# A change to a kernel

A Trainium2 kernel in raw Bass. Each change is traced through the code before it is run; then its result is given, and at the end why.

## The inputs

From the reference program:

~~~python
D_MODEL = 1024
BATCH = 1
SEQ = 1024
DEPTH = 1
DEC_BATCH = 1
DEC_SEQ = 64
PAST_LEN = 128
CHUNK = 64
SB_HEADS = 8
SB_HEAD_DIM = 128
SB_WIDTH = SB_HEADS * SB_HEAD_DIM
Q_BLOCK = 128
HG_HEADS = 8
HG_KEY_DIM = 128
HG_VAL_DIM = 128
HG_KEY_WIDTH = HG_HEADS * HG_KEY_DIM
HG_VAL_WIDTH = HG_HEADS * HG_VAL_DIM
HG_BLOCK = CHUNK // 4
LB_FLOOR = 1e-30
N_EXPERTS = 64
TOP_K = 8
N_GROUPS = 8
TOPK_GROUPS = 4
D_EXPERT = 256
D_SHARED = 256
ROUTE_SCALE = 2.5
EXPERT_BLOCK = 128
NEG_BIG = -1e9
ALPHA = (2 * DEPTH) ** 0.25
BETA = (8 * DEPTH) ** -0.25
LN_EPS = 1e-5
RMS_EPS = 1e-6
IN_SPLITS = (SB_WIDTH, SB_WIDTH, SB_WIDTH, HG_KEY_WIDTH, HG_KEY_WIDTH, HG_VAL_WIDTH, HG_VAL_WIDTH, D_MODEL, D_MODEL)
IN_WIDTH = sum(IN_SPLITS)
kernel_name = "stickbreak_hgrn2_moe_deepnorm_stream"
F32 = jnp.float32
_drawn_inputs = setup_inputs
def setup_inputs(seed: int = 0) -> dict:
    key = jax.random.key(seed)
    ks = jax.random.split(key, 24)
    def nrm(k, shape, scale):
        return jax.random.normal(k, shape, F32) * scale
    col_scale = jnp.asarray(np.concatenate(
        [np.full((s,), BETA if i in (2, 5) else 1.0, np.float32) for i, s in enumerate(IN_SPLITS)]))
    return {
        "x_prompt": nrm(ks[0], (BATCH, SEQ, D_MODEL), 1.0),
        "x_sample": nrm(ks[1], (DEC_BATCH, DEC_SEQ, D_MODEL), 1.0),
        "cache_sb_k": nrm(ks[2], (DEPTH, DEC_BATCH, PAST_LEN, SB_HEADS, SB_HEAD_DIM), 1.0),
        "cache_sb_v": nrm(ks[3], (DEPTH, DEC_BATCH, PAST_LEN, SB_HEADS, SB_HEAD_DIM), BETA),
        "state_hgrn": nrm(ks[4], (DEPTH, DEC_BATCH, HG_HEADS, HG_KEY_DIM, HG_VAL_DIM), 0.5),
        "ln_in_g": 1.0 + nrm(ks[5], (D_MODEL,), 0.02),
        "ln_in_b": nrm(ks[6], (D_MODEL,), 0.02),
        "w_in": nrm(ks[7], (DEPTH, D_MODEL, IN_WIDTH), D_MODEL ** -0.5) * col_scale,
        "w_out": nrm(ks[8], (DEPTH, SB_WIDTH, D_MODEL), SB_WIDTH ** -0.5 * BETA),
        "hg_norm": 1.0 + nrm(ks[9], (DEPTH, HG_VAL_DIM), 0.02),
        "hg_lb_logits": nrm(ks[10], (DEPTH, HG_KEY_WIDTH), 0.1),
        "ln1_g": 1.0 + nrm(ks[11], (DEPTH, D_MODEL), 0.02),
        "ln1_b": nrm(ks[12], (DEPTH, D_MODEL), 0.02),
        "w_router": nrm(ks[13], (DEPTH, D_MODEL, N_EXPERTS), D_MODEL ** -0.5),
        "router_bias": nrm(ks[14], (DEPTH, N_EXPERTS), 0.01),
        "w_exp_gate": nrm(ks[15], (DEPTH, N_EXPERTS, D_MODEL, D_EXPERT), D_MODEL ** -0.5),
        "w_exp_up": nrm(ks[16], (DEPTH, N_EXPERTS, D_MODEL, D_EXPERT), D_MODEL ** -0.5),
        "w_exp_down": nrm(ks[17], (DEPTH, N_EXPERTS, D_EXPERT, D_MODEL), D_EXPERT ** -0.5 * BETA),
        "w_sh_gate": nrm(ks[18], (DEPTH, D_MODEL, D_SHARED), D_MODEL ** -0.5),
        "w_sh_up": nrm(ks[19], (DEPTH, D_MODEL, D_SHARED), D_MODEL ** -0.5),
        "w_sh_down": nrm(ks[20], (DEPTH, D_SHARED, D_MODEL), D_SHARED ** -0.5 * BETA),
        "ln2_g": 1.0 + nrm(ks[21], (DEPTH, D_MODEL), 0.02),
        "ln2_b": nrm(ks[22], (DEPTH, D_MODEL), 0.02),
    }
def setup_inputs(seed=0):
    import zlib
    import numpy as np
    out = dict(_drawn_inputs(seed))
    spreads = {}
    factors = {'cache_sb_k': 3.578, 'state_hgrn': 8.0, 'hg_norm': 3.02, 'ln2_g': 2.749, 'ln2_b': 2.828}
    for name, (base, spread) in spreads.items():
        noise = np.random.default_rng([zlib.crc32(name.encode()), seed]).standard_normal(out[name].shape)
        drawn = base * np.exp(spread * noise) if base else spread * noise
        out[name] = __import__('jax').numpy.asarray(drawn.astype(out[name].dtype))
    for name, factor in factors.items():
        out[name] = (out[name] * factor).astype(out[name].dtype)
    return out
~~~

## The kernel

This version passes the check below. Parts that the changes do not touch are left out, as marked.

~~~python
from contextlib import ExitStack
import concourse.bass as bass
import numpy as np
from concourse import mybir
F32 = mybir.dt.float32
I32 = mybir.dt.int32
U32 = mybir.dt.uint32
F32R = mybir.dt.float32r
ACT = mybir.ActivationFunctionType
ALU = mybir.AluOpType
AX = mybir.AxisListType
P = 128
D = 1024
KT = D // P
SEQ, DEC, PAST = 1024, 64, 128
T = SEQ + DEC
NT = (T + P - 1) // P
HEADS = 8
NE, NGRP, TOPG, TOPK = 64, 8, 4, 8
EPG = NE // NGRP
FE = 256
ROUTE_SCALE = 2.5
NEG_BIG = -1e9
ALPHA = 2.0 ** 0.25
LN_EPS, RMS_EPS = 1e-5, 1e-6
LB_FLOOR = 1e-30
SCALE = P ** -0.5
LN_SHIFT = 50
LN2 = float(np.log(2.0))
# ... lines 30 to 38 stand in the diff
PLACE_CAP = [next(cap for end, cap in RANK_CAPS if r < end) for r in range(NE)]
LEAST = min(PLACE_CAP)
OVB = max(min(n * -(-(T - LEAST) // P), (T * TOPK - n * (LEAST + 1)) // P + n) for n in range(1, NE + 1)
          if n * (LEAST + 1) <= T * TOPK)
SLOTS = NE * CAP + OVB * P
LEVELS = [1, 2, 4, 8, 16, 32, 64]
NL = len(LEVELS)
CHUNKS = [(0, 368), (368, 368), (736, 352)]
(C_SQ, C_SK, C_SV, C_HQ, C_HF, C_HI, C_HG, C_GS, C_GH) = range(0, 9 * D, D)
def rows(t):
    return P if t < NT - 1 else T - P * (NT - 1)
def absolute(dve, out, x):
    return dve.scalar_tensor_tensor(out=out, in0=x, scalar=-1.0, in1=x, op0=ALU.mult, op1=ALU.max)
class Chain:
    def __init__(self, eng, sem):
        self.eng, self.sem, self.n = eng, sem, 0
    def __call__(self, ins):
        self.n += 1
        ins.then_inc(self.sem, 1)
        self.eng.wait_ge(self.sem, self.n)
class Phase:
    def __init__(self, nc, names, software_dma=()):
        self.nc, self.stack = nc, ExitStack()
        self.sems = [self.stack.enter_context(nc.semaphore(n)) for n in names.split()]
        self.queued = [self.sems[names.split().index(n)] for n in software_dma]
# ... lines 64 to 95 left out
def build(nc, a, o):
    ctx = ExitStack()
    with ctx:
        def sb(name, shape, dt=F32):
            return ctx.enter_context(nc.sbuf_tensor(name, shape, dt))
# ... lines 101 to 109 left out
        before = sb("before", [P, P])
# ... lines 111 to 116 left out
        dest_d = dram("dest_d", [P, NT, TOPK], U32)
        picks_d = dram("picks_d", [P, NT, TOPK], U32)
        pairs_d = dram("pairs_d", [P, NT * TOPK * 2], U32)
        step_d, limit_d = dram("step_d", [P, NE]), dram("limit_d", [P, NE])
        def first_experts(stack, suffix):
            return [stack.enter_context(nc.sbuf_tensor(n + suffix, shape, dt)) for n, shape, dt in (
                ("wg", [P, 2, KT, FE], F32), ("wu", [P, 2, KT, FE], F32), ("wd", [P, 2, 2, D], F32), ("xg", [P, 2, GROUPS, D // 4], F32),
                ("tab", [P, NE, 2], U32), ("tabw", [P, NE, 2], F32), ("tb", [NE, CAP, 2], U32), ("tbf", [NE, CAP], F32),
# ... lines 125 to 140 left out
        with Phase(nc, " ".join((SHARED_SEMAPHORES, BRIDGE_SEMAPHORES, EXPERT_SEMAPHORES))) as (block, sems):
# ... lines 142 to 148 left out
            bufs = [wg, wu, wd, xg] + [c2.enter_context(nc.sbuf_tensor(n, shape, F32)) for n, shape in (
                ("sl", [P, 2 * CAP]), ("yo", [P, 2, 2, D]))]
# ... lines 151 to 154 left out
def constants(nc, ident, ones, before):
    with Phase(nc, "set_up") as (block, (set_up,)):
        @block.gpsimd
        def _(pool):
# ... lines 159 to 162 left out
            pool.affine_select(out=before[:, :], in_=before[:, :], compare_op=ALU.is_ge, fill=0.0, base=-1,
                               pattern=[[1, P]], channel_multiplier=-1).then_inc(set_up, 1)
            pool.affine_select(out=ident[:, :], in_=ident[:, :], compare_op=ALU.not_equal, fill=1.0, base=0,
                               pattern=[[-1, P]], channel_multiplier=1).then_inc(set_up, 1)
# ... lines 167 to 178 left out
COLUMNS = {"q": C_SQ, "k": C_SK, "v": C_SV, "hq": C_HQ, "hf": C_HF, "hi": C_HI, "hg": C_HG, "gs": C_GS, "gh": C_GH}
PARTS = [(0, 256), (256, 256), (512, 256), (768, 256), (SEQ, DEC)]
# ... lines 181 to 183 left out
def attention_units():
# ... lines 185 to 189 left out
    out.append((3, NT - 1, SEQ, DEC, 0, True, True, False))
    out.append((3, -1, SEQ, DEC, 0, False, False, True))
    return out
class MixerSteps:
    def __init__(self):
# ... lines 195 to 198 left out
        for h in range(HEADS):
# ... lines 200 to 205 left out
            todo = self.three("hg", h) + self.three("gh", h) + self.three("gs", h)
# ... lines 207 to 225 left out
    def next_head(self, h):
        return sum((self.three(k, h) for k in ("hq", "v", "q", "k", "V", "K")), []) + [("X", h, 0)]
# ... lines 228 to 245 left out
def mixer(nc, a, o, xn_d, st, xT, woh, wol, ps, ident, ones, before, trir, cap, masks, lbc, small, mT_d):
    S = MixerSteps()
# ... lines 248 to 251 left out
    base = 4
# ... lines 253 to 256 left out
    with ExitStack() as c:
        def sb(name, shape, dt=F32):
            return c.enter_context(nc.sbuf_tensor(name, shape, dt))
        w = c.enter_context(Weights(nc, "w_mix"))
        qT, kT, rT, bT, kh, tmp, lsa, hg, gh, gs, oT, osbT = (
            sb(n + "_m", [P, T]) for n in "qT kT rT bT kh tmp lsa hg gh gs oT osbT".split())
# ... lines 263 to 279 left out
        with Phase(nc, "arrived0 arrived1 rounded split mm_done act_read dve_read hn_in ck_in cv_in s_in v_out k_out s_out m_out "
# ... lines 281 to 304 left out
            def destination(kind, h, i):
# ... lines 306 to 308 left out
                if kind == "X":
# ... lines 310 to 313 left out
                return {"q": qT, "k": kT, "v": rT, "hf": bT, "hi": rT, "hg": hg, "gh": gh, "gs": gs, "N": rs}[kind][:, c0:c0 + cw]
            def source(n):
# ... lines 316 to 319 left out
                if kind == "X":
                    return ps[:, bank, 0:P]
                return ps[:, bank, 0:CHUNKS[i][1]]
            def room_for(eng, kind, h, seen):
# ... lines 324 to 332 left out
                if kind == "gs":
                    eng.wait_ge(m_out, 16 * h)
            @block.sync
            def _(sp):
# ... lines 337 to 355 left out
                def cache_keys_in(h):
                    if h:
                        sp.wait_ge(mm_done, S.at["X", h - 1, 0] + 1)
# ... lines 359 to 363 left out
                def merged_out(h):
                    sp.wait_ge(merged, h + 1 if h < HEADS - 1 else HEADS - 1 + len(CHUNKS))
                    sp.dma_start(mT_d[:, h, :], gs[:, :]).then_inc(m_out, 16)
# ... lines 367 to 395 left out
                for g in range(2, NG):
                    load(g)
                    h, i = (g - base) // 9, (g - base) % 9
                    if g >= base and i == 3:
# ... lines 400 to 408 left out
                    if g >= base and i == (5 if h + 1 < HEADS else 4) and h:
                        merged_out(h - 1)
                    if g >= base and i == 6 and h + 1 < HEADS:
# ... lines 412 to 427 left out
            def _(pe):
                def fill(span):
                    for n in range(*span):
# ... lines 431 to 450 left out
                        elif kind == "X":
# ... lines 452 to 461 left out
                def attention(h):
                    u0 = NU * h
                    def scores(n):
# ... lines 465 to 474 left out
                        if j < 0:
                            S.wait_evacuated(pe, read, "X", h, 1)
# ... lines 477 to 523 left out
                    for n in range(NU + 1):
                        if n + LEAD < NU:
                            scores(n + LEAD)
                        fill(S.attn[h][n])
# ... lines 528 to 533 left out
                def hgrn(h):
                    def products(cn):
                        j, c0, m, slot, xo = NT * h + cn, cn * P, rows(cn), cn // 2 % 2, cn % 2 * P
# ... lines 537 to 545 left out
                        for i in SLOT_LEVELS[cn // 2]:
                            xs = x[:, slot, i, xo:xo + m]
# ... lines 548 to 553 left out
                        pe.transpose(ps[:m, KE, 0:P], x[:, slot, NL, xo:xo + m], ident[:, :]).then_inc(ke_done, 1)
# ... lines 555 to 577 left out
                    fill(S.hgrn[h][0])
                    products(0)
                    for cn in range(NT):
                        if cn + 1 < NT:
                            products(cn + 1)
                        fill(S.hgrn[h][cn + 1])
# ... lines 584 to 593 left out
                for t in range(NT):
                    turn(t)
                    if t in (3, 4, 6, 7):
                        n = (3, 4, 6, 7).index(t)
                        fill((n, n + 1))
                fill((4, S.pre[1]))
# ... lines 600 to 602 left out
                fill(S.tail)
            @block.scalar
            def _(act):
                seen = set()
                rounded_next = base
# ... lines 608 to 697 left out
                def hgrn(h):
# ... lines 699 to 717 left out
                    act.activation(eb[:, 0:NT - 1], bT[:, P - 1:SEQ:P], ACT.Exp).then_inc(eb_done, 1)
# ... lines 719 to 725 left out
                    for cn in range(NT):
# ... lines 727 to 731 left out
                        if cn == 5:
# ... lines 733 to 735 left out
                            for kind in ("hg", "gh", "gs"):
# ... lines 737 to 739 left out
                            sigmoid(gs[:, :], gs[:, :])
                            log_set()
                        if cn in (3, 7, 8):
                            b, width = cn // 4 * 512 if cn < 8 else SEQ, DEC if cn == 8 else 512
# ... lines 744 to 791 left out
            def _(dve):
# ... lines 793 to 810 left out
                def last_gates():
                    dve.wait_ge(silu_done, 2 * HEADS)
                    dve.wait_ge(sg_done, 4 * HEADS)
                    dve.tensor_tensor(gs[:, :], gs[:, :], osbT[:, :], ALU.mult).then_inc(g_done, 1)
                    dve.tensor_tensor(gh[:, :], gh[:, :], hg[:, :], ALU.mult).then_inc(g_done, 1)
                def last_merge():
# ... lines 817 to 823 left out
                    for i, (c0, cw) in enumerate(CHUNKS):
# ... lines 825 to 829 left out
                        dve.tensor_tensor(gs[:, part], gs[:, part], gh[:, part], ALU.add).then_inc(merged, 1)
# ... lines 831 to 911 left out
                def hgrn(h):
                    def seg(ap, w_, hw, side):
                        return ap[:, 0:w_].rearrange("p (g u) -> p g u", u=2 * hw)[:, :, side * hw:side * hw + hw]
                    def diffs(p):
# ... lines 916 to 924 left out
                        for i in SLOT_LEVELS[p]:
                            hw = LEVELS[i]
                            mid = b.rearrange("p (g u) -> p g u", u=2 * hw)[:, :, hw - 1:hw].to_broadcast([P, cw // (2 * hw), hw])
# ... lines 928 to 932 left out
                        dve.tensor_tensor(x[:, e0, NL, 0:cw].rearrange("p (g u) -> p g u", u=u),
                                          bs[:, :, u - 1:u].to_broadcast([P, cw // u, u]), bs, ALU.subtract).then_inc(diff_done, 1)
                    def scores(cn):
# ... lines 936 to 945 left out
                        dve.tensor_reduce(aT[:m, j % 2, 0:m], pm[:m, j % 2, 0:s, 0:m].rearrange("p l t -> p t l"), AX.X,
# ... lines 947 to 1054 left out
            def _(pool):
                g = 0
                def split_due(done):
                    nonlocal g
                    while g < NG and (g < 2 or S.last[g - 2] <= done):
# ... lines 1060 to 1062 left out
                        if g < base:
                            pool.tensor_copy(w.high[:, g % 2, :, :], w.raw[:, g % 2, :, :]).then_inc(rounded, 1)
                            pool.wait_ge(rounded, g + 1)
                        else:
                            pool.wait_ge(high_ready, g - base + 1)
                        split_low(pool, w.low[:, g % 2, :, :], w.raw[:, g % 2, :, :], w.high[:, g % 2, :, :]).then_inc(split, 1)
                        g += 1
                def merge(h, i):
# ... lines 1071 to 1082 left out
                    if i == 2:
                        pool.wait_ge(u_raw, 3 * h + 3)
                        pool.tensor_tensor(gs[:, :], gs[:, :], gh[:, :], ALU.add).then_inc(merged, 1)
# ... lines 1086 to 1102 left out
                def hgrn(h):
# ... lines 1104 to 1124 left out
                    for cn in range(NT):
# ... lines 1126 to 1135 left out
                        if cn == 7:
# ... lines 1137 to 1142 left out
                            pool.tensor_tensor(gs[:, :], gs[:, :], osbT[:, :], ALU.mult).then_inc(g_done, 1)
# ... lines 1144 to 1150 left out
                def keep(ap, at, pattern, cm):
                    nonlocal n
                    pool.affine_select(out=ap, in_=ap, compare_op=ALU.is_ge, fill=0.0, base=at, pattern=pattern,
                                       channel_multiplier=cm).then_inc(built, 1)
# ... lines 1155 to 1180 left out
                    hgrn(h)
SHARED_SEMAPHORES = "kept yo0 yo1 xi0 xi1 stored0 stored1 y_left y_right x_clear tab_s early_in"
BRIDGE_SEMAPHORES = ("r_in par_in m_in0 m_in1 x_in0 x_in1 m_high m_low mm_done sum_done dve_s var_ready root_ready scaled y_ready t_done h_copied "
                     "r_done s_done chosen_done routed pos_done slot_read dest_done sent filled w_in g_done u_done sl_done h_done d_done pooled "
                     "cnt_done ranked ordered planned tb_in tb_f tbT_done")
EXPERT_SEMAPHORES = ("x_g_in0 x_g_in1 x_g_in2 x_u_in0 x_u_in1 x_u_in2 x_d_in0 x_d_in1 x_dh x_dl x_xt_done x_g_done x_u_done x_s_done x_h_s "
                     "x_h_high x_h_done x_d_done x_y_ready x_w_ready x_st0 x_st1 x_h2_clear x_y_merged x_ahead_in")
def bridge(nc, block, both, sems, a, ps, ident, ones, before, st, woh, wol, mT_d, xn_d, h2_d, ys_d, tok_d, plan_d, gates_d, only_d, dest_d,
           picks_d, pairs_d, step_d, limit_d, place, order, early):
    ewg, ewu, ewd, exg, tab, tabw, tb, tbf, twice, tabq = early
    FILL = SLOTS // P
    with ExitStack() as c:
        def sb(name, shape, dt=F32):
            return c.enter_context(nc.sbuf_tensor(name, shape, dt))
        mT = sb("mTo", [P, 2, HEADS, P])
        mh, ml = (sb(n, [P, 2, HEADS, P], F32R) for n in ("mTh", "mTl"))
        gcol, bcol = sb("gcol1", [P, D]), sb("bcol1", [P, D])
        y = sb("y1", [P, 2, D])
        xT = sb("h2T", [P, KT, T])
        wr, rb = sb("wr", [P, KT, NE]), sb("rb", [P, NE])
        wg, wu, wd = sb("swg", [P, KT, FE]), sb("swu", [P, KT, FE]), sb("swd", [P, 2, D])
        hT, sl, ys = sb("shT", [P, 2, T]), sb("ssl", [P, 2, 368]), sb("ys", [P, 2, D])
        gates, chosen = sb("gates", [P, NT, NE]), sb("chosen", [P, NT, NE])
        picks = sb("picks", [P, NT, TOPK], U32)
# ... lines 1205 to 1213 stand in the diff
        pairs = sb("pairs", [P, NT, TOPK, 2], U32)
        dest = sb("dest", [P, NT, TOPK], U32)
        num = sb("num", [P, 4, NE])
        quad, quarter = xT[:NE, 0, 0:GROUPS * P].rearrange("e (g q s) -> e g q s", g=GROUPS, q=4), sb("quarter", [P, 1])
        numi, rowi, rowf = sb("numi", [P, NE], I32), sb("rowi", [P, 1], I32), sb("rowf", [P, 1])
# ... lines 1219 to 1225 stand in the diff
        tie, key, more, fewer, room, limit = (hot[:, k, :] for k in range(6))
        OB, TB, RB, POS, G, U = (0, 1), 2, 4, 5, 6, 7
        NUM, BASE, STEP, _ = (num[:, k, :] for k in range(4))
        gu = [(f, ci) for ci in range(3) for f in range(2)]
        down = [(t, b) for t in range(NT) for b in range(2)]
        kept, yo0, yo1, xi0, _, stored0, stored1, y_left, y_right, x_clear, tab_s, early_in = both
        (r_in, par_in, m_in0, m_in1, x_in0, x_in1, m_high, m_low, mm_done, sum_done, dve_s, var_ready, root_ready,
         scaled, y_ready, t_done, h_copied, r_done, s_done, chosen_done, routed, pos_done, slot_read, dest_done, sent,
         filled, w_in, g_done, u_done, sl_done, h_done, d_done, pooled, cnt_done, ranked, ordered, planned,
         tb_in, tb_f, tbT_done) = sems
        x_in, m_in, stored, y_out = (x_in0, x_in1), (m_in0, m_in1), (stored0, stored1), (yo0, yo1)
        def cols(b):
            return slice(b * 512, (b + 1) * 512)
        @block.sync
        def _(sp):
            def m_load(t):
                m = rows(t)
                if t >= 2:
                    sp.wait_ge(m_low, t - 1)
                sp.dma_start(mT[:, t % 2, :, 0:m], mT_d[:, :, t * P:t * P + m]).then_inc(m_in[t % 2], 16)
            def x_load(t):
                m = rows(t)
                if t >= 2:
                    sp.wait_ge(stored[t % 2], 16 * (t // 2))
# ... lines 1250 to 1252 left out
            x_load(0)
            m_load(1)
            x_load(1)
            sp.dma_start(gcol[:, :], a["ln1_g"][0].partition_broadcast(P)).then_inc(par_in, 16)
            sp.dma_start(bcol[:, :], a["ln1_b"][0].partition_broadcast(P)).then_inc(par_in, 16)
            sp.dma_start(wr[:, :, :], a["w_router"][0].rearrange("(k p) n -> p k n", p=P)).then_inc(r_in, 16)
            sp.dma_start(rb[:, :], a["router_bias"][0].partition_broadcast(P)).then_inc(r_in, 16)
            sp.wait_ge(pooled, 4)
            sp.dma_start(tok_d.rearrange("(p n) o -> p (n o)", p=P), fill[:, :]).then_inc(filled, 16)
            for dst, n in ((wg, "w_sh_gate"), (wu, "w_sh_up"), (wd, "w_sh_down")):
                sp.dma_start(dst[:, :, :], a[n][0].rearrange("(k p) n -> p k n", p=P)).then_inc(w_in, 16)
            for t in range(NT):
                m = rows(t)
                if t + 2 < NT:
                    m_load(t + 2)
                sp.wait_ge(y_ready, t + 1)
                sp.dma_start(h2_d[t * P:t * P + m, :], y[:m, t % 2, :]).then_inc(stored[t % 2], 16)
                if t + 2 < NT:
                    x_load(t + 2)
            sp.wait_ge(mm_done, 2 * NT)
            for e in range(STATIC):
                for raw, n in ((ewg, "w_exp_gate"), (ewu, "w_exp_up")):
                    sp.dma_start(raw[:, e, :, :], a[n][0, e]).then_inc(early_in, 16)
                sp.dma_start(ewd[:, e, :, :], a["w_exp_down"][0, e].rearrange("(k p) n -> p k n", p=P)).then_inc(early_in, 16)
            sp.wait_ge(routed, NT)
            sp.dma_start(gates_d[0:SEQ, :].rearrange("(t p) e -> p t e", p=P), gates[:, 0:NT - 1, :]).then_inc(kept, 16)
            sp.dma_start(gates_d[SEQ:T, :], gates[:DEC, NT - 1, :]).then_inc(kept, 16)
            sp.dma_start(picks_d[:, :, :], picks[:, :, :]).then_inc(kept, 16)
            sp.wait_ge(dest_done, NT)
            sp.dma_start(dest_d[:, :, :], dest[:, :, :]).then_inc(kept, 16)
            sp.dma_start(pairs_d[:, :], pairs[:, :, :, :].rearrange("p t k o -> p (t k o)")).then_inc(kept, 16)
            sp.wait_ge(sent, 16 * NT * TOPK)
            sp.dma_start(tb[:, :, :].rearrange("e s o -> e (s o)"), tok_d[0:NE * CAP, :].rearrange("(e s) o -> e (s o)", e=NE)) \
                .then_inc(tb_in, 16)
            sp.wait_ge(planned, 1)
            sp.dma_start(plan_d[0:OVB, :], plan[0:OVB, 0:1]).then_inc(kept, 16)
            sp.dma_start(plan_d[OVB:OVB + 1, :], plan[0:1, 1:2]).then_inc(kept, 16)
            sp.dma_start(only_d[:, :], only[0:OVB, :]).then_inc(kept, 16)
            sp.dma_start(step_d[:, :], STEP).then_inc(kept, 16)
            sp.dma_start(limit_d[:, :], limit[:, :]).then_inc(kept, 16)
            sp.wait_ge(early_in, 16 * 3 * STATIC)
            sp.wait_ge(stored[0], 16 * 5)
            sp.wait_ge(stored[1], 16 * 4)
        @block.tensor
        def _(pe):
            def project(t, b):
                m = rows(t)
                if b == 0:
                    pe.wait_ge(m_low, t + 1)
                if t:
                    pe.wait_ge(sum_done, 2 * (t - 1) + b + 1)
                for k in range(HEADS):
                    mm = split_product(pe, ps[:m, OB[b], :], mh[:, t % 2, k, 0:m], ml[:, t % 2, k, 0:m], woh[:, k, cols(b)],
                                       wol[:, k, cols(b)], k == 0, k == HEADS - 1)
                mm.then_inc(mm_done, 1)
            def turn(t):
                m = rows(t)
# ... lines 1310 to 1325 left out
            def positions(t):
# ... lines 1327 to 1330 left out
                mm = pe.matmul(ps[:m, POS, 0:NE], before[:m, :m], chosen[:m, t, :], start=True, stop=t == 0)
# ... lines 1332 to 1334 left out
            def counts():
# ... lines 1336 to 1338 left out
                pe.matmul(ps[:, RB, 0:NE], ones[:DEC, :], chosen[:DEC, t, :], start=False, stop=True)
                pe.matmul(ps[:NE, RB, NE:NE + 1], acc[:, t % 2, :], ones[:, 0:1], start=True, stop=False)
                pe.matmul(ps[:NE, RB, NE:NE + 1], chosen[:DEC, t, :], ones[:DEC, 0:1], start=False, stop=True).then_inc(cnt_done, 1)
# ... lines 1342 to 1421 left out
        def _(dve):
            ch = Chain(dve, dve_s)
            def sums(t):
                m = rows(t)
                stt = st[:m, t % 2, :]
                dve.wait_ge(x_in[t % 2], 16 * (t // 2 + 1))
                for b in range(2):
                    half = y[:m, t % 2, cols(b)]
                    dve.wait_ge(mm_done, 2 * t + b + 1)
                    dve.scalar_tensor_tensor(out=half, in0=half, scalar=ALPHA, in1=ps[:m, OB[b], :], op0=ALU.mult,
                                             op1=ALU.add).then_inc(sum_done, 1)
                    dve.wait_ge(sum_done, 2 * t + b + 1)
                    ch(dve.bn_stats(stt[:, 6 * b:6 * b + 6], half))
                ch(dve.bn_aggr(stt[:, 12:14], stt[:, 0:12]))
                dve.tensor_scalar(stt[:, 14:15], stt[:, 13:14], LN_EPS, None, ALU.add).then_inc(var_ready, 1)
            def scale(t):
                m = rows(t)
                yt, stt = y[:m, t % 2, :], st[:m, t % 2, :]
                dve.wait_ge(root_ready, t + 1)
                ch(dve.reciprocal(stt[:, 16:17], stt[:, 15:16]))
                ch(dve.tensor_scalar(yt, yt, stt[:, 12:13], stt[:, 16:17], ALU.subtract, ALU.mult))
                if t == 0:
                    dve.wait_ge(par_in, 32)
                dve.tensor_tensor(yt, yt, gcol[:m, :], ALU.mult).then_inc(scaled, 1)
# ... lines 1446 to 1473 stand in the diff
                    dve.wait_ge(pos_done, t)
                if t == 0:
                    dve.tensor_copy(acc[:, 1, :], chosen[:, 0, :]).then_inc(chosen_done, 1)
                elif t < NT - 1:
                    dve.wait_ge(chosen_done, t)
                    dve.tensor_tensor(acc[:, (t + 1) % 2, :], acc[:, t % 2, :], chosen[:, t, :], ALU.add).then_inc(chosen_done, 1)
                ch(dve.tensor_tensor(gates[:m, t, :], chosen[:m, t, :], sc, ALU.mult))
                ch(dve.tensor_reduce(tot[:m, 0:1], gates[:m, t, :], AX.X, ALU.add))
                ch(dve.reciprocal(tot[:m, 1:2], tot[:m, 0:1]))
                mm = dve.tensor_scalar(gates[:m, t, :], gates[:m, t, :], tot[:m, 1:2], ROUTE_SCALE, ALU.mult, ALU.mult)
                mm.then_inc(routed, 1)
                dve.wait_ge(routed, t + 1)
            def slots(t):
                m = rows(t)
                dve.wait_ge(pos_done, t + 1)
                pos = ps[:m, POS, 0:NE]
                B = [m, TOPK, NE]
# ... lines 1491 to 1503 stand in the diff
                dve.wait_ge(dest_done, t + 1)
            def hidden(n):
                f, ci = gu[n]
                c0, cw = CHUNKS[ci]
                dve.wait_ge(sl_done, n + 1)
                dve.wait_ge(u_done, n + 1)
                dve.tensor_tensor(hT[:, f, c0:c0 + cw], sl[:, n % 2, 0:cw], ps[:, U, 0:cw], ALU.mult).then_inc(h_done, 1)
            def ranks():
                for out, number in ((tie, NUM), (tie_col, rowf[:, 0:1])):
                    ch(dve.tensor_scalar(out[:, :], number, -1.0, float(STATIC), ALU.mult, ALU.add))
                    ch(dve.tensor_scalar(out[:, :], out[:, :], 0.0, float(NE * 2 * SEQ), ALU.max, ALU.mult))
                    ch(dve.tensor_tensor(out[:, :], out[:, :], number, ALU.subtract))
                dve.wait_ge(cnt_done, 1)
                ch(dve.scalar_tensor_tensor(out=key[:, :], in0=ps[:, RB, 0:NE], scalar=float(NE), in1=tie[:, :], op0=ALU.mult,
                                            op1=ALU.add))
                ch(dve.scalar_tensor_tensor(out=key_col[:NE, :], in0=ps[:NE, RB, NE:NE + 1], scalar=float(NE), in1=tie_col[:NE, :],
                                            op0=ALU.mult, op1=ALU.add))
                ch(dve.tensor_scalar(more[:NE, :], key[:NE, :], key_col[:NE, 0:1], None, ALU.is_gt))
                ch(dve.tensor_reduce(place_col[:NE, :], more[:NE, :], AX.X, ALU.add))
                ch(dve.tensor_scalar(fewer[:NE, :], key[:NE, :], key_col[:NE, 0:1], None, ALU.is_lt))
                dve.tensor_scalar(place[:NE, :], NUM[:NE, :], place_col[:NE, 0:1], None, ALU.is_equal).then_inc(ranked, 1)
            def blocks():
                dve.wait_ge(ordered, 1)
                ch(dve.tensor_copy(order[0:1, :], ps[0:1, RB, 2 * NE:3 * NE]))
                ends = [end for end, _ in RANK_CAPS]
                sizes = [cap for _, cap in RANK_CAPS]
                for n in range(len(sizes) - 1):
                    ch(dve.tensor_scalar(cnt[:, 0, :], ps[:, RB, 3 * NE:4 * NE], float(ends[n]), float(sizes[n + 1] - sizes[n]), ALU.is_ge,
                                         ALU.mult))
                    if n == 0:
                        ch(dve.tensor_scalar(room[:, :], cnt[:, 0, :], float(sizes[0]), None, ALU.add))
                    else:
                        ch(dve.tensor_tensor(room[:, :], room[:, :], cnt[:, 0, :], ALU.add))
                ch(dve.tensor_tensor(cnt[:, 0, :], ps[:, RB, 0:NE], room[:, :], ALU.subtract))
                for k in range(-(-(T - LEAST) // P)):
                    ch(dve.tensor_scalar(cnt[:, 1, :], cnt[:, 0, :], float(P * k), None, ALU.is_gt))
                    if k == 0:
                        ch(dve.tensor_copy(cnt[:, 2, :], cnt[:, 1, :]))
                    else:
                        ch(dve.tensor_tensor(cnt[:, 2, :], cnt[:, 2, :], cnt[:, 1, :], ALU.add))
                ch(dve.tensor_tensor_scan(cnt[:, 3, :], one64[:, :], cnt[:, 2, :], 0.0, ALU.mult, ALU.add))
                ch(dve.tensor_tensor(cnt[:, 1, :], cnt[:, 3, :], cnt[:, 2, :], ALU.subtract))
                ch(dve.tensor_tensor(limit[:, :], BASE, room[:, :], ALU.add))
                ch(dve.tensor_scalar(STEP, cnt[:, 1, :], float(P), float(NE * CAP), ALU.mult, ALU.add))
                ch(dve.tensor_tensor(STEP, STEP, limit[:, :], ALU.subtract))
                ch(dve.tensor_scalar(cnt[:, 0, :], cnt[:, 3, :], rowf[:, 0:1], None, ALU.is_le))
                ch(dve.tensor_reduce(planf[:, 0:1], cnt[:, 0, :], AX.X, ALU.add))
                ch(dve.tensor_scalar(planf[:, 0:1], planf[:, 0:1], float(NE - 1), None, ALU.min))
                ch(dve.tensor_copy(planf[:, 1:2], cnt[:, 3, NE - 1:NE]))
                ch(dve.tensor_copy(plan[:, :], planf[:, :]))
                dve.tensor_scalar(only[:, :], NUM, planf[:, 0:1], None, ALU.is_equal).then_inc(planned, 1)
            def tables():
                dve.wait_ge(tb_in, 16)
                dve.tensor_copy(quad[:, :, :, :], tb[:, :, 0].rearrange("e (g s) -> e g s", g=GROUPS).unsqueeze(2)
# ... lines 1558 to 1564 stand in the diff
                dve.wait_ge(tbT_done, 2)
                for j, m in ((0, P), (1, CAP - P)):
                    dve.tensor_copy(tab[:m, :, j], ps[:m, RB, 2 * j * NE:(2 * j + 1) * NE]).then_inc(tab_s, 1)
                    dve.tensor_copy(tabw[:, :, j], ps[:, RB, (2 * j + 1) * NE:(2 * j + 2) * NE]).then_inc(tab_s, 1)
            dve.wait_ge(m_high, 1)
            split_low(dve, ml[:, 0, :, :], mT[:, 0, :, :], mh[:, 0, :, :]).then_inc(m_low, 1)
            dve.wait_ge(pooled, 4)
# ... lines 1572 to 1577 stand in the diff
                scale(t)
                if t == 5:
                    hidden(0)
                if t == 8:
                    hidden(2)
                if t >= 2:
                    route(t - 2)
                if t == 6:
                    hidden(1)
                if t == 8:
                    hidden(3)
                if t >= 3:
                    slots(t - 3)
            route(NT - 2)
            slots(NT - 3)
            route(NT - 1)
            slots(NT - 2)
            hidden(4)
            slots(NT - 1)
            ranks()
            hidden(5)
            blocks()
            tables()
        @block.scalar
        def _(act):
# ... lines 1603 to 1677 left out
        def _(pool):
            def low(t):
                m = rows(t)
                tile = [x[:, t % 2, :, 0:m] for x in (mT, mh, ml)]
                pool.wait_ge(m_high, t + 1)
                split_low(pool, tile[2], tile[0], tile[1]).then_inc(m_low, 1)
            def shift(t):
                m = rows(t)
                pool.wait_ge(scaled, t + 1)
                pool.tensor_tensor(y[:m, t % 2, :], y[:m, t % 2, :], bcol[:m, :], ALU.add).then_inc(y_ready, 1)
            def send(t):
                m = rows(t)
                pool.wait_ge(dest_done, t + 1)
                if t == 0:
                    pool.wait_ge(filled, 16)
                for k in range(TOPK):
                    pool.indirect_dma_start(out=tok_d[:, :], out_offset=bass.IndirectOffsetOnAxis(ap=dest[:m, t, k:k + 1], axis=0),
                                            in_=pairs[:m, t, k, :], in_offset=None, bounds_check=last_slot,
                                            oob_is_err=False).then_inc(sent, 16)
            last_slot = pool.to_reg(SLOTS - 1)
            pool.memset(fill[:, :], NOBODY).then_inc(pooled, 1)
            pool.iota(tokens[:, :], pattern=[[P, NT]], base=0, channel_multiplier=1).then_inc(pooled, 1)
            pool.iota(numi[:, :], pattern=[[1, NE]], base=0, channel_multiplier=0).then_inc(pooled, 1)
            pool.iota(rowi[:, :], pattern=[[0, 1]], base=0, channel_multiplier=1).then_inc(pooled, 1)
            pool.wait_ge(m_low, 1)
# ... lines 1703 to 1716 stand in the diff
                    low(t + 1)
                shift(t)
                if t >= 4:
                    send(t - 4)
            for t in range(NT - 4, NT):
                send(t)
            pool.wait_ge(stored[0], 16 * 5)
            pool.wait_ge(stored[1], 16 * 4)
            last_quarter = pool.to_reg(4 * T - 1)
            pool.wait_ge(mm_done, 2 * NT)
            pool.memset(exg[:, :, :, :], 0.0).then_inc(x_clear, 1)
            pool.wait_ge(x_clear, 1)
            pool.wait_ge(tab_s, 1)
            for g in range(-(-PLACE_CAP[0] // QUAD)):
                pool.indirect_dma_start(out=exg[:, 0, g, :], out_offset=None, in_=h2_d[:, :].rearrange("t (q n) -> (t q) n", q=4),
                                        in_offset=bass.IndirectOffsetOnAxis(ap=tabq[:, g, 0:1], axis=0),
                                        bounds_check=last_quarter, oob_is_err=False).then_inc(xi0, 16)
def experts(nc, block, both, sems, a, ps, ident, h2_d, ys_d, order, tab, tabw, tabq, bufs):
    wg, wu, wd, xg, sl, yo = bufs
    second = [cap - P for cap in PLACE_CAP]
    tiles = [1 + (n > 0) for n in second]
    groups = [-(-cap // QUAD) for cap in PLACE_CAP]
    upto = [sum(tiles[:e]) for e in range(NE + 1)]
    of_buffer = [[sum(tiles[r] for r in range(b, e, 2)) for e in range(NE + 1)] for b in range(2)]
# ... lines 1741 to 1743 left out
    with ExitStack() as c:
        def sb(name, shape, dt=F32):
            return c.enter_context(nc.sbuf_tensor(name, shape, dt))
# ... lines 1747 to 1749 left out
        xT = sb("xgT", [P, 2, KT, CAP])
        hT = sb("hT", [P, 2 * CAP])
# ... lines 1752 to 1755 left out
        kept, yo0, yo1, xi0, xi1, h2_stored0, h2_stored1, y_left, y_right, x_clear, tab_s, early_in = both
# ... lines 1757 to 1985 left out
def late_slots(nc, tok_d, dest_d, picks_d, pairs_d, step_d, limit_d):
    with ExitStack() as c:
        def sb(name, shape, dt=F32):
            return c.enter_context(nc.sbuf_tensor(name, shape, dt))
        dest, picks = sb("ldest", [P, NT, TOPK], U32), sb("lpicks", [P, NT, TOPK], U32)
        pairs, step = sb("lpairs", [P, NT, TOPK, 2], U32), sb("lstep", [P, NE])
        numi, num, limit = sb("lnumi", [P, NE], I32), sb("lnum", [P, NE]), sb("llimit", [P, NE])
        lim = sb("llim", [P, NT * TOPK])
        pf, df, before = (sb(n, [P, NT * TOPK]) for n in ("lpf", "ldf", "lbefore"))
        hot, prod = sb("lhot", [P, TOPK, NE]), sb("lprod", [P, TOPK, NE])
        with Phase(nc, "lin numbered ldve placed lout", ("lout",)) as (block, (lin, numbered, ldve, placed, lout)):
            @block.sync
            def _(sp):
                for dst, src in ((dest[:, :, :], dest_d[:, :, :]), (picks[:, :, :], picks_d[:, :, :]), (step[:, :], step_d[:, :]),
# ... lines 2000 to 2003 left out
            def _(dve):
# ... lines 2005 to 2008 left out
                ch(dve.tensor_copy(pf[:, :], picks[:, :, :].rearrange("p t k -> p (t k)")))
                for t in range(NT):
                    mine = slice(t * TOPK, (t + 1) * TOPK)
                    B = [P, TOPK, NE]
                    ch(dve.tensor_tensor(hot[:, :, :], num[:, :].unsqueeze(1).to_broadcast(B),
                                         pf[:, mine].unsqueeze(2).to_broadcast(B), ALU.is_equal))
                    ch(dve.tensor_tensor(prod[:, :, :], hot[:, :, :], step[:, :].unsqueeze(1).to_broadcast(B), ALU.mult))
                    ch(dve.tensor_reduce(df[:, mine], prod[:, :, :], AX.X, ALU.add))
                    ch(dve.tensor_tensor(prod[:, :, :], hot[:, :, :], limit[:, :].unsqueeze(1).to_broadcast(B), ALU.mult))
                    ch(dve.tensor_reduce(lim[:, mine], prod[:, :, :], AX.X, ALU.add))
                ch(dve.tensor_copy(before[:, :], dest[:, :, :].rearrange("p t k -> p (t k)")))
                ch(dve.tensor_scalar(pf[:, :], before[:, :], float(LATE), -float(LATE), ALU.is_ge, ALU.mult))
                ch(dve.tensor_tensor(before[:, :], before[:, :], pf[:, :], ALU.add))
                ch(dve.tensor_tensor(pf[:, :], before[:, :], lim[:, :], ALU.is_lt))
                ch(dve.tensor_scalar(pf[:, :], pf[:, :], 16.0 * LATE, None, ALU.mult))
                ch(dve.tensor_tensor(df[:, :], df[:, :], before[:, :], ALU.add))
                ch(dve.tensor_tensor(df[:, :], df[:, :], pf[:, :], ALU.add))
                dve.tensor_copy(dest[:, :, :].rearrange("p t k -> p (t k)"), df[:, :]).then_inc(placed, 1)
# ... lines 2027 to 2033 left out
            def _(pool):
                last_slot = pool.to_reg(SLOTS - 1)
                pool.iota(numi[:, :], pattern=[[1, NE]], base=0, channel_multiplier=0).then_inc(numbered, 1)
                pool.wait_ge(placed, 1)
                for t in range(NT):
                    m = rows(t)
                    for k in range(TOPK):
                        pool.indirect_dma_start(out=tok_d[:, :], out_offset=bass.IndirectOffsetOnAxis(ap=dest[:m, t, k:k + 1], axis=0),
                                                in_=pairs[:m, t, k, :], in_offset=None, bounds_check=last_slot,
                                                oob_is_err=False).then_inc(lout, 16)
                pool.wait_ge(lout, 16 * NT * TOPK)
def overflow(nc, a, ps, ident, h2_d, ys_d, tok_d, plan_d, gates_d, only_d, dest_d, picks_d, pairs_d, step_d, limit_d, bufs):
    wg, wu, wd, xg, sl, yo = bufs
    with ExitStack() as c:
        idx = c.enter_context(nc.sbuf_tensor("oidx", [P, 2], U32))
        gr, on, pr = (c.enter_context(nc.sbuf_tensor(n, [P, NE], F32)) for n in ("ogr", "oon", "opr"))
# ... lines 2050 to 2055 left out
        with nc.Fori(0, OVB) as i:
            with nc.If(i < total):
                with Phase(nc, "oin ocl ox ot ocp ogu os oh od osc oy oout oblocks", ("ox", "oout")) as (block, (
                        oin, cleared, ox, ot, ocp, ogu, os_, oh, od, osc, oy, oout, oblocks)):
                    first = NE * CAP + i * P
# ... lines 2061 to 2112 left out
                    def _(dve):
# ... lines 2114 to 2123 left out
                        dve.tensor_reduce(wt_[:, :], pr[:, :], AX.X, ALU.add).then_inc(osc, 1)
# ... lines 2125 to 2193 left out
_OUTS = [(1, SEQ, D), (1, DEC, D), (1, 1, SEQ, HEADS, P), (1, 1, SEQ, HEADS, P), (1, 1, HEADS, P, P),
# ... lines 2195 to 2211 left out
~~~

## The check

Each version is built for the chip and then run in the instruction-level simulator with its race detector on. The run must end, and the outputs must be finite and agree with the reference within bounds. A version can fail by a data race, a semaphore race, a deadlock, NaN or inf, wrong values, a read of memory that it has not written, or a refusal by the build. The simulator fills memory that was never written with NaN and refuses most reads of bytes that still belong to an earlier tile. The race detector takes semaphore waits and drains, with what follows from them, as order. Queue order serves between TensorE's matmuls and transposes, except in the row-tile case below; on another engine it does not order a compute instruction's write after an earlier compute instruction's read, whatever the distance. It also counts as data races, when nothing orders them, two engines on one PSUM bank and 32-partition quadrant, reads included; two matmuls from different row tiles of one tiling mode into one bank and quadrant; and two Pool instructions in which different Q7 cores both read or both write the same 16 partitions, the cores being counted from each operand's start partition. A wait on an engine's compute instruction covers its earlier compute instructions. Most reads of SBUF or PSUM bytes last written under another tensor's name are refused, padding included.

## Change 1, to the kernel above

~~~diff
--- before.py
+++ after.py
@@ -30,9 +30,10 @@
 CAP = 192
 LOW = 64
 LATE = 1 << 16
+KEYS = 2 * SEQ
 NOBODY = 4 * T
 STATIC = 2
-RANK_CAPS = [(4, 192), (10, 176), (28, 160), (40, 152), (50, 144), (NE, 128)]
+RANK_CAPS = [(4, 192), (20, 144), (NE, 128)]
 QUAD = 32
 GROUPS = CAP // QUAD
 DEEP = 3
@@ -1205,9 +1206,9 @@
         s = sb("rs_", [P, 2, NE])
         sbm, rep = sb("sbm", [P, NE]), sb("rep", [P, NE])
         g8, gs = sb("g8", [P, NGRP, 8]), sb("gs", [P, NGRP])
-        cmp_ = sb("cmp_", [P, 2, NGRP, NGRP])
-        earlier = sb("earlier", [P, NGRP, NGRP])
-        rank, top, tot = sb("rank", [P, 3, NGRP]), sb("top", [P, 8]), sb("tot", [P, 2])
+        best, left, barred = sb("best", [P, 8]), sb("left", [P, NGRP]), sb("barred", [P, NGRP])
+        top, last_key, tot = sb("top", [P, 8]), sb("last_key", [P, 8]), sb("tot", [P, 2])
+        code, key_base = sb("code", [P, NE]), sb("key_base", [P, NE])
         only = sb("only", [P, NE])
         fill = sb("fill", [P, 2 * FILL], U32)
         tokens = sb("tokens", [P, NT], U32)
@@ -1219,7 +1220,7 @@
         cnt, slot = sb("cnt", [P, 4, NE]), sb("slot", [P, NE])
         acc = sb("acc", [P, 2, NE])
         hot, prod = sb("hot", [P, TOPK, NE]), sb("prod_", [P, TOPK, NE])
-        pf, df = sb("pf", [P, TOPK]), sb("df", [P, TOPK])
+        pf = sb("pf", [P, TOPK])
         one64 = sb("one64", [P, NE])
         plan, planf = sb("plan", [P, 2], I32), sb("planf", [P, 2])
         tie_col, key_col, place_col = (sb(n, [P, 1]) for n in ("tie_col", "key_col", "place_col"))
@@ -1446,28 +1447,22 @@
             def route(t):
                 m = rows(t)
                 sc = s[:m, t % 2, :]
-                B = [m, NGRP, NGRP]
                 if t == 0:
-                    dve.wait_ge(pooled, 9)
+                    dve.wait_ge(pooled, 7)
                     dve.wait_ge(r_in, 32)
                 dve.wait_ge(s_done, t + 1)
                 ch(dve.tensor_tensor(sbm[:m, :], sc, rb[:m, :], ALU.add))
                 for g in range(NGRP):
                     ch(dve.max(g8[:m, g, :], sbm[:m, g * EPG:(g + 1) * EPG]))
                 ch(dve.tensor_tensor(gs[:m, :], g8[:m, :, 0], g8[:m, :, 1], ALU.add))
-                own, other = gs[:m, :].unsqueeze(2).to_broadcast(B), gs[:m, :].unsqueeze(1).to_broadcast(B)
-                ch(dve.tensor_tensor(cmp_[:m, 0, :, :], other, own, ALU.is_gt))
-                ch(dve.tensor_tensor(cmp_[:m, 1, :, :], other, own, ALU.is_equal))
-                ch(dve.tensor_tensor(cmp_[:m, 1, :, :], cmp_[:m, 1, :, :], earlier[:m, :, :], ALU.mult))
-                ch(dve.tensor_tensor(cmp_[:m, 0, :, :], cmp_[:m, 0, :, :], cmp_[:m, 1, :, :], ALU.add))
-                ch(dve.tensor_reduce(rank[:m, 0, :], cmp_[:m, 0, :, :], AX.X, ALU.add))
-                ch(dve.tensor_scalar(rank[:m, 1, :], rank[:m, 0, :], float(TOPG), None, ALU.is_lt))
-                ch(dve.tensor_scalar(rank[:m, 2, :], rank[:m, 1, :], -1.0, -NEG_BIG, ALU.add, ALU.mult))
+                ch(dve.max(last_key[:m, :], gs[:m, :]))
+                ch(dve.tensor_copy(best[:m, 0:TOPG], last_key[:m, 0:TOPG]))
+                ch(dve.match_replace(left[:m, :], best[:m, :], gs[:m, :], 4 * NEG_BIG))
+                ch(dve.tensor_scalar(barred[:m, :], left[:m, :], 2 * NEG_BIG, -2 * NEG_BIG, ALU.is_lt, ALU.mult))
                 v3 = sbm[:m, :].rearrange("p (g e) -> p g e", g=NGRP)
-                ch(dve.tensor_tensor(v3, v3, rank[:m, 1, :].unsqueeze(2).to_broadcast([m, NGRP, EPG]), ALU.mult))
-                ch(dve.tensor_tensor(v3, v3, rank[:m, 2, :].unsqueeze(2).to_broadcast([m, NGRP, EPG]), ALU.add))
+                ch(dve.scalar_tensor_tensor(out=v3, in0=barred[:m, :].unsqueeze(2).to_broadcast([m, NGRP, EPG]), scalar=NEG_BIG, in1=v3,
+                                            op0=ALU.add, op1=ALU.min))
                 ch(dve.max(top[:m, :], sbm[:m, :]))
-                ch(dve.max_index(picks[:m, t, :], top[:m, :], sbm[:m, :]))
                 ch(dve.match_replace(rep[:m, :], top[:m, :], sbm[:m, :], 4 * NEG_BIG))
                 ch(dve.tensor_scalar(chosen[:m, t, :], rep[:m, :], 2 * NEG_BIG, None, ALU.is_lt))
                 if t >= 1:
@@ -1491,13 +1486,14 @@
                 ch(dve.tensor_scalar(slot[:m, :], pos, float(CAP), float(LATE), ALU.is_ge, ALU.mult))
                 dve.tensor_tensor(slot[:m, :], slot[:m, :], pos, ALU.add).then_inc(slot_read, 1)
                 dve.wait_ge(slot_read, t + 1)
-                ch(dve.tensor_tensor(slot[:m, :], slot[:m, :], BASE[:m, :], ALU.add))
-                ch(dve.tensor_copy(pf[:m, :], picks[:m, t, :]))
-                ch(dve.tensor_tensor(hot[:m, :, :], NUM[:m, :].unsqueeze(1).to_broadcast(B),
+                ch(dve.tensor_tensor(slot[:m, :], slot[:m, :], key_base[:m, :], ALU.add))
+                ch(dve.tensor_tensor(slot[:m, :], slot[:m, :], chosen[:m, t, :], ALU.mult))
+                ch(dve.max(last_key[:m, :], slot[:m, :]))
+                ch(dve.max_index(picks[:m, t, :], last_key[:m, :], slot[:m, :]))
+                ch(dve.tensor_scalar(pf[:m, :], picks[:m, t, :], float(CAP - KEYS), -1.0, ALU.mult, ALU.add))
+                ch(dve.tensor_tensor(dest[:m, t, :], pf[:m, :], last_key[:m, :], ALU.add))
+                ch(dve.tensor_tensor(hot[:m, :, :], code[:m, :].unsqueeze(1).to_broadcast(B),
                                      pf[:m, :].unsqueeze(2).to_broadcast(B), ALU.is_equal))
-                ch(dve.tensor_tensor(prod[:m, :, :], hot[:m, :, :], slot[:m, :].unsqueeze(1).to_broadcast(B), ALU.mult))
-                ch(dve.tensor_reduce(df[:m, :], prod[:m, :, :], AX.X, ALU.add))
-                ch(dve.tensor_copy(dest[:m, t, :], df[:m, :]))
                 ch(dve.tensor_copy(pairs[:m, t, :, 0], tokens[:m, t:t + 1].to_broadcast([m, TOPK])))
                 ch(dve.tensor_tensor(prod[:m, :, :], hot[:m, :, :], gates[:m, t, :].unsqueeze(1).to_broadcast(B), ALU.mult))
                 dve.tensor_reduce(pairs[:m, t, :, 1].bitcast(F32), prod[:m, :, :], AX.X, ALU.add).then_inc(dest_done, 1)
@@ -1558,7 +1554,7 @@
                                 .to_broadcast([NE, GROUPS, 4, QUAD])).then_inc(tb_f, 1)
                 dve.tensor_copy(tbf[:, :], tb[:, :, 0]).then_inc(tb_f, 1)
                 dve.tensor_copy(twice[:, :, :], tb[:, P:P + LOW, 1].bitcast(F32).unsqueeze(1).to_broadcast([NE, 2, LOW])).then_inc(tb_f, 1)
-                dve.wait_ge(pooled, 13)
+                dve.wait_ge(pooled, 11)
                 dve.wait_ge(tbT_done, 1)
                 dve.tensor_scalar(tabq[:, :, :].rearrange("p g e -> p (g e)"), ps[:, POS, 0:GROUPS * NE], 4.0, quarter[:, 0:1], ALU.mult,
                                   ALU.add).then_inc(tab_s, 1)
@@ -1572,6 +1568,9 @@
             ch(dve.tensor_copy(NUM, numi[:, :]))
             ch(dve.tensor_copy(rowf[:, 0:1], rowi[:, :]))
             ch(dve.tensor_scalar(BASE, NUM, float(CAP), None, ALU.mult))
+            ch(dve.tensor_scalar(key_base[:, :], NUM, float(KEYS), 1.0, ALU.mult, ALU.add))
+            ch(dve.tensor_scalar(code[:, :], NUM, float(CAP - KEYS), -1.0, ALU.mult, ALU.add))
+            ch(dve.memset(best[:, :], -4 * NEG_BIG))
             ch(dve.memset(one64[:, :], 1.0))
             for t in range(NT):
                 sums(t)
@@ -1703,14 +1702,10 @@
             low(1)
             for x in (picks[:, NT - 1, :], dest[:, NT - 1, :], pairs[:, NT - 1, :, :]):
                 pool.memset(x, 0).then_inc(pooled, 1)
-            pool.memset(earlier[:, :, :], 1.0).then_inc(pooled, 1)
-            pool.wait_ge(pooled, 8)
-            pool.affine_select(out=earlier[:, :, :], in_=earlier[:, :, :], compare_op=ALU.is_ge, fill=0.0, base=-1,
-                               pattern=[[1, NGRP], [-1, NGRP]], channel_multiplier=0).then_inc(pooled, 1)
-            pool.wait_ge(pooled, 9)
+            pool.wait_ge(pooled, 7)
             for q in range(4):
                 pool.memset(quarter[QUAD * q:QUAD * (q + 1), :], float(q)).then_inc(pooled, 1)
-            pool.wait_ge(pooled, 13)
+            pool.wait_ge(pooled, 11)
             pool.wait_ge(par_in, 32)
             for t in range(NT):
                 if t >= 1 and t + 1 < NT:
~~~

### Trace

1. The hunks in order.
 - Constants: `KEYS = 2 * SEQ` (2048) is new, and `RANK_CAPS` goes from six bands to three.
 - Buffers: `cmp_`, `earlier` and `rank` go; `best`, `left`, `barred`, `last_key`, `code` and `key_base` come; `df` goes.
 - `route(t)`: group choice is now `max`, `match_replace` and one `scalar_tensor_tensor`. The first pooled wait is 7. `max_index` into `picks` leaves this function.
 - `slots(t)`: a key is built in `slot`, and `max` and `max_index` write `last_key` and `picks[:m, t, :]`. `pf`, `dest` and `hot` are derived from them.
 - `tables()`: the pooled wait goes from 13 to 11.
 - DVE set-up: `key_base`, `code` and `best` are written.
 - Pool: the `earlier` memset and select go; waits become 7 and 11.

2. RANK_CAPS. PLACE_CAP is 192 for places 0 to 3, 144 for 4 to 19 and 128 for 20 to 63. LEAST stays 128, so OVB and SLOTS do not move. In `blocks()`, sizes are [192, 144, 128]. Trip n=0 gives 192 minus 48 where the place is at least 4, and n=1 subtracts 16 more where it is at least 20. `second` takes 64, 16 and 0, and `groups` 6, 5 and 4; a cap of 144 already existed in the old list. Slots past a smaller cap go to the overflow blocks through `limit`. This closes on the printed lines; the expert body is left out.

3. Pooled counts. `fill`, `tokens`, `numi` and `rowi` give 4. The three memsets of `picks`, `dest` and `pairs` at NT-1 give 7, and the four `quarter` memsets 11. Route waits 7, which covers the NT-1 memsets before DVE writes those bytes; tables waits 11, which covers `quarter`. The counts agree.

4. Space per partition. Gone: 512 + 256 + 96 + 32 = 896 bytes. Added: 32 × 4 + 256 × 2 = 640 bytes. It shrinks.

5. Does the group choice still give four groups? `dve.max(last_key, gs)` sorts eight scores, and `best[:, 0:4]` takes the top four. `best[:, 4:8]` keeps 4e9 from the set-up memset, which matches no score. `match_replace` puts -4e9 at the four matches, one per listed value, so a tie still yields four. `barred` is 2e9 for chosen groups and 0 otherwise. Adding NEG_BIG gives 1e9 or -1e9, and min with `v3` leaves a chosen group's score as it is and forces -1e9 elsewhere. With 32 live candidates the later top eight come from chosen groups, and `rep < -2e9` marks exactly eight. The values are right.

6. Are the keys unique and exact? For a chosen expert e the key is pos + 2048e + 1, plus 65536 if pos is at least 192. The largest is below 129024 + 65536 + 1089, under 2^24, which the Trainium skill's vector page gives as the limit of exact integers. 65536 is 32 × 2048, so late expert e lands in the bucket of e + 32. Late has pos at least 192 and the other, if not late, has pos below 192; two late ones lie in different buckets. Unchosen keys are 0. The eight maxima are distinct and `max_index` gives e. `pf` is e(192 - 2048) - 1, so `dest` is 192e + pos + late, the old value. `code` equals `pf` at e exactly, so `hot` selects the gate. This closes for values; the order among the eight differs, but `picks`, `dest` and `pairs` are permuted together.

7. Same-engine ordering of the new instructions. `last_key` is shared by `route` and `slots`; each write and read is wrapped in `ch`, which waits on `dve_s` after every instruction. `slot` before it is waited through `slot_read`. `best` rows, `code` and `key_base` are set under `ch` before the loop. `chosen[:, t]` was written in `route(t)` under `ch`, at least one call earlier. `scalar_tensor_tensor` has one output equal in place to in1, with a broadcast in0 in SBUF, all starting at partition 0. No hazard remains on DVE itself.

8. Moved write: who reads `picks`? SP does:
 `sp.wait_ge(routed, NT)`, two `gates_d` transfers, then `sp.dma_start(picks_d[:, :, :], picks[:, :, :]).then_inc(kept, 16)`, and only after it `sp.wait_ge(dest_done, NT)`.
 Formerly `picks[:m, t, :]` was written in `route(t)` before `routed` rose, so `routed` at 9 covered every column. Now `max_index` sits in `slots(t)`, after which `dest_done` rises to t + 1.

9. The calls run by hand. Trip t=3 of the DVE loop does `route(1)` then `slots(0)`. Trip t=8 does `route(6)` then `slots(5)`. The tail is `route(7)`, `slots(6)`, `route(8)`, `slots(7)`, `hidden(4)`, `slots(8)`. `routed` reaches 9 at the end of `route(8)`. At that value columns 0 to 6 of `picks` are written, while 7 and 8 are not.

10. Could another wait on SP order the transfer after `slots(7)` and `slots(8)`? The last waits that SP has passed before it are `y_ready`, `mm_done` 18 and `routed` 9. `y_ready` reaching 9 follows `scale(8)`, and `mm_done` follows the projections; neither depends on `slots(7)`. The two `gates_d` transfers only increment `kept` and no wait follows them. The wait on `dest_done` comes after the transfer has been issued, so it orders nothing for it. In the other direction, `slots` waits `pos_done` and `slot_read`, never `kept`, so the DVE write is not held behind the read either. The DMA read of `picks[:, 7:9, :]` and the DVE `max_index` writes there are unordered both ways.

11. What else could follow? If the transfer runs early, column 7 has had no write at all (the Pool memset covers only column 8), so an unwritten read is possible, and a stale `picks_d` would spoil `late_slots`. Both depend on timing: `slots(7)` writes `picks` about seven DVE instructions after `routed`, while the transfer has its start-up delay. The race needs no such timing.

12. Other readers of moved data: `dest` and `pairs` are still read after `dest_done`, by SP and by Pool's `send`. `gates` is still complete at `routed`. These hold.

13. Weighing: values, counts, space and DVE order close. The `picks_d` transfer under `routed` is unordered against the `picks` writes of `slots(7)` and `slots(8)` on every schedule, so the forecast is a data race, with an unwritten read as the lesser possibility.

Verdict before the run: it fails with a data race (chance of passing: 4 in 100).

### Result

The version failed with a data race.

~~~text
RaceCondition: Single-core race (core 0)
WRITE(picks) without proper synchronization with prior op READ(picks) that updates kept to 48, but this WRITE only waited on kept >= 0. The prior op is SDMA packets on HWDGE queue of SP (qSPDynamicHW) engines 0,1,2,3,4,5,6,7,8,9,10,11,12,13,14,15 (#225 on engine 0).
Prior Instruction I-16780 :  SP DMACopy out=[dt.uint32@picks_d_set:[[72, 128], [1, 72]]] in=[dt.uint32@picks_set:[[72, 128], [1, 72]]] queue=qSPDynamicHW mode=Copy oob_is_err=True cce_op=AluOpType.bypass single_packet=False ant_dge_precooked=True  update:S[kept]+=16
Current Instruction I-18504 : DVE MaxIndex wait:S[dve_s]>=315 out=[dt.uint32@picks_set+56:[[72, 128], [1, 8]]] in=[dt.float32@last_key_set:[[8, 128], [1, 8]], dt.float32@slot_set:[[64, 128], [1, 64]]]  update:S[dve_s]++1
~~~

## Trying a fix

Step 10 found it: I-18504, the `max_index` at `picks_set+56`, is column 7's write in `slots(7)`; I-16780 is the `picks_d` transfer raising `kept` to 48. The transfer must follow `dest_done` at NT, which covers every `max_index`; swapping two SP lines supplies that.

~~~diff
--- before.py
+++ after.py
@@ -1279,6 +1279,6 @@
             sp.dma_start(gates_d[0:SEQ, :].rearrange("(t p) e -> p t e", p=P), gates[:, 0:NT - 1, :]).then_inc(kept, 16)
             sp.dma_start(gates_d[SEQ:T, :], gates[:DEC, NT - 1, :]).then_inc(kept, 16)
+            sp.wait_ge(dest_done, NT)
             sp.dma_start(picks_d[:, :, :], picks[:, :, :]).then_inc(kept, 16)
-            sp.wait_ge(dest_done, NT)
             sp.dma_start(dest_d[:, :, :], dest[:, :, :]).then_inc(kept, 16)
             sp.dma_start(pairs_d[:, :], pairs[:, :, :, :].rearrange("p t k o -> p (t k o)")).then_inc(kept, 16)
~~~

With `dest_done` at 9, all nine `max_index` writes are complete before SP issues the read, and no later printed line writes `picks`. The transfer stays third on `kept`, so that total and order hold, and no DVE wait depends on it, so no deadlock arises. No buffer is added. What remains is a fault hidden by the first one, most likely in the left-out expert body under the new `RANK_CAPS`, or in the new key arithmetic. Chance of passing: 89 in 100.

The patched version passed the check.

The patched version passed, so the transfer is ordered after the `max_index` writes and the forecast's second fault did not appear; it was not run on a chip. The patch cures the race. It gives up only the chance for the `picks_d` transfer to start under the last `slots` calls. All three parts of the change stay, and no other printed reader of the moved data needs mending.

## Why change 1 failed

The rule comes from the check's text: only semaphore waits and drains, with what follows from them, order the two accesses. In the passing kernel `max_index` into `picks` stood inside `route(t)`, ahead of the `routed` increment, so `sp.wait_ge(routed, NT)` covered every column.

A chip could be harmed too: the Trainium skill's DMA page says that semaphore waits happen on the issuing sequencer, so this transfer could copy old bytes of columns 7 and 8 to `picks_d`, which `late_slots` uses to compute destinations (not run).

The trace in hindsight. Steps 8 to 10 decided it.

Step 11's "about seven DVE instructions after `routed`" is six when counted: the `max_index` is the sixth instruction of `slots(7)`, waits not counted. Step 9's "while 7 and 8 are not" holds only for `max_index`, since Pool's memset had already written column 8; step 11 says so.

Step 2 left the expert body open. The patched version settles that the new caps, group choice and keys meet the check. The possible unwritten read of column 7 went with the same moved wait, so the patched version lacks it.

To carry over. When a change moves the write of a buffer from one helper to a later one, find every reader of the new bytes, DMAs included, and check that semaphore waits or drains, directly or through a chain, order it after the new write, down to the last tiles.
